# A change to a kernel

A Trainium2 kernel in raw Bass. Each change is traced through the code before it is run; then its result is given, and at the end why.

## The inputs

From the reference program:

~~~python
D_MODEL = 1024
BATCH = 1
SEQ = 512
DEPTH = 2
N_EVEN = (DEPTH + 1) // 2
N_ODD = DEPTH // 2
D_FF = 2816
RMS_EPS = 1e-6
ROPE_THETA = 10000.0
GLA_HEADS = 4
GLA_DK = 64
GLA_DV = 128
GLA_GATE_RANK = 16
GLA_GATE_TAU = 16.0
GLA_CHUNK = 64
POOL_WINDOWS = (2, 4, 8, 16)
POOL_GROUPS = 4
POOL_GROUP_DIM = 128
POOL_DIM = POOL_GROUPS * POOL_GROUP_DIM
ATT_HEADS = 8
ATT_KV_HEADS = 2
ATT_HEAD_DIM = 128
IDX_HEADS = 4
IDX_DIM = 64
TOPK_MAX = 256
Q_BLOCK = 128
EVEN_SIZES = (GLA_HEADS * GLA_DK, GLA_HEADS * GLA_DK, GLA_HEADS * GLA_DV, GLA_HEADS * GLA_DV, GLA_GATE_RANK, POOL_DIM)
EVEN_IN = sum(EVEN_SIZES)
EVEN_SPLITS = tuple(int(s) for s in np.cumsum(EVEN_SIZES)[:-1])
EVEN_MIX = GLA_HEADS * GLA_DV + POOL_DIM
ODD_SIZES = (ATT_HEADS * ATT_HEAD_DIM, ATT_KV_HEADS * ATT_HEAD_DIM, ATT_KV_HEADS * ATT_HEAD_DIM, IDX_HEADS * IDX_DIM, IDX_DIM, IDX_HEADS)
ODD_IN = sum(ODD_SIZES)
ODD_SPLITS = tuple(int(s) for s in np.cumsum(ODD_SIZES)[:-1])
CHUNK = 64
def setup_inputs(seed=0):
    out = dict(first_inputs(seed))
    for name, value in second_inputs(seed + 1).items():
        if name != "x":
            out[name + "_2"] = value
    return out
def setup_inputs(seed=0):
    import zlib
    import numpy as np
    out = dict(_drawn_inputs(seed))
    spreads = {}
    factors = {'ffn1_norm': 3.213,
     'ffn2_norm': 4.175,
     'gla_out_norm': 14.901,
     'pool_scale': 10.645,
     'final_norm': 2.782,
     'ada_b_2': 3.18,
     'a_norm_w_2': 3.113,
     'b_qn_w_2': 8.0,
     'b_kn_w_2': 8.0}
    for name, (base, spread) in spreads.items():
        noise = np.random.default_rng([zlib.crc32(name.encode()), seed]).standard_normal(out[name].shape)
        drawn = base * np.exp(spread * noise) if base else spread * noise
        out[name] = __import__('jax').numpy.asarray(drawn.astype(out[name].dtype))
    for name, factor in factors.items():
        out[name] = (out[name] * factor).astype(out[name].dtype)
    return out
~~~

## The kernel

This version passes the check below. Parts that the changes do not touch are left out, as marked.

~~~python
from contextlib import ExitStack
import concourse.bass as bass
from concourse import mybir
ALU = mybir.AluOpType
ACT = mybir.ActivationFunctionType
AX = mybir.AxisListType
F32 = mybir.dt.float32
F32R = mybir.dt.float32r
I32 = mybir.dt.int32
P = 128
T = 512
D = 1024
# ... lines 13 to 31 left out
FOX_HEADS, FOX_DH = 16, 64
INV_BLOCK = 16
INV_PART = 64
RAW, SPLIT, BANKS = 4, 4, 4
# ... lines 36 to 66 left out
class Steps:
    def __init__(self, sem, names, lead=0):
        self.sem, self.names, self.n, self.lead = sem, list(names), len(names), lead
        self.at = {name: k + 1 + lead for k, name in enumerate(self.names)}
        assert len(self.at) == self.n
        self.next = 0
    def done(self, name):
        assert self.names[self.next % self.n] == name, (name, self.names[self.next % self.n])
        self.next += 1
        return self.sem, 1
    def after(self, name, turn=0):
        return self.sem, turn * self.n + self.at[name]
    def turns_before(self, turn):
        return self.sem, turn * self.n + self.lead
# ... lines 81 to 84 left out
def first_and_second_block(nc, a, out):
    with ExitStack() as ctx:
        def sem(name):
            return ctx.enter_context(nc.semaphore(name))
# ... lines 89 to 108 left out
        sq = [tile(f"sq{k}", 46 + k) for k in range(2)]
# ... lines 110 to 116 left out
        ident, ones, ones64 = sb("ident", P), sb("ones", P), sb("ones64", P)
# ... lines 118 to 129 left out
        eps_c, half_pi, nfox_b, dt_b, neg_a, eps2_c, eps_qk = (small[:, k:k + 1] for k in range(7))
# ... lines 131 to 145 left out
        bank = [ctx.enter_context(nc.psum_tensor(f"bank{k}", [P, T], F32)) for k in range(8)]
# ... lines 147 to 150 left out
        block_done = sem("block_done")
        tile_free = sem("tile_free")
# ... lines 153 to 170 left out
        both_added, three_added, low_added, all_added = (sem(f"{n}_added") for n in ("both", "three", "low", "all"))
# ... lines 172 to 298 left out
        def down_act(act, b0, kts, after, begun=0):
# ... lines 300 to 316 left out
        def down_dve(dve, b0, t0, kts, scale, after=None, begun=0, behind=None):
# ... lines 318 to 443 left out
            def after(k):
                fold_hi(act, gain, k, ready, count0)
                square_act(act, r, k, ready, count0)
            return after
        def fold_dve(dve, gain, run, ready, count0):
            def after(k):
                dve.wait_ge(ready, count0 + k)
                dve.wait_ge(x_hi_done, KT * run + k + 1)
                x = slice(k * T, k * T + T)
                dve.scalar_tensor_tensor(x_lo[:, x], hres[:, x], gain[:, k:k + 1], x_hi[:, x].bitcast(F32),
                                         ALU.mult, ALU.subtract).then_inc(x_ready, 1)
# ... lines 455 to 504 left out
        def ffn_sp(sp, f, wi, wo, behind=None):
            b0, _ = BASE[f"ffn{f}"]
            def own(o, i=0, n=0, raws=0):
# ... lines 508 to 653 left out
        def ffn_dve(dve, f, r, after, first=None, gain=None):
# ... lines 655 to 814 left out
        def seven_pe(pe, f, one):
# ... lines 816 to 842 left out
            pe.sem_inc(block_done, 2 * SEVEN_N)
# ... lines 844 to 848 left out
        def left_act(act, f, n):
# ... lines 850 to 853 left out
            else:
                act.wait_ge(block_done, b - 3 + SPLIT + 1)
            act.activation(w_hi[slot_of(f, 1)][:, RIGHT_H], w_raw[raw_of(b) % RAW][:, LEFT_H], ACT.Copy).then_inc(left_hi, 1)
        def both_act(act, f, n):
# ... lines 858 to 861 left out
            else:
                act.wait_ge(block_done, seven_block(f, 0) - 2 + SPLIT + 1)
            act.activation(w_hi[slot_of(f, 2)][:, LEFT_H], w_both[:], ACT.Copy).then_inc(both_hi, 1)
        def row_act(act, f, n):
# ... lines 866 to 869 left out
            else:
                act.wait_ge(block_done, b - 4 + SPLIT + 1)
            act.activation(w_hi[slot_of(f, 0)][:], w_raw[raw_of(b) % RAW][:], ACT.Copy).then_inc(row_hi, 1)
        def low_act(act, f, n):
# ... lines 874 to 877 left out
            else:
                act.wait_ge(block_done, b - 1 + SPLIT + 1)
# ... lines 880 to 901 left out
        def seven_h_hi(act, f, n):
            act.wait_ge(prod_done, seven_pair(f, n))
            if n == OWN_LAST:
                act.wait_ge(own_lo, 4 * SEVEN.index(f) + 4)
            act.activation(h_hi[:, col(seven_col(SEVEN_AT + n))], prod[(SEVEN_AT + n) % 2][:], ACT.Copy).then_inc(h_hi_done, 1)
        def next_hi(act, f, k):
# ... lines 908 to 911 left out
            act.activation(w_hi[b % SPLIT][:], w_raw[raw_of(b) % RAW][:], ACT.Copy).then_inc(w_hi_done, 1)
        def seven_act(act, f):
# ... lines 914 to 918 left out
            def high(s):
                act.wait_ge(prod_done, pair + s)
                if s == 1:
                    act.wait_ge(own_lo, 4 * SEVEN.index(f) + 3)
# ... lines 923 to 938 left out
            for n in range(SEVEN_N):
                if n + 1 < SEVEN_N:
                    row_act(act, f, n + 1)
                else:
                    act.sem_inc(w_hi_done, 2 * SEVEN_N)
# ... lines 944 to 1010 left out
        def seven_dve(dve, f):
# ... lines 1012 to 1014 left out
            def gate(s):
                o = o0 + 2 * s
                dve.wait_ge(block_done, SPLIT + b0 + o + 1)
                dve.tensor_tensor(gate_s[s][:], bank[(t0 + o) % BANKS][:], rstd[:], ALU.mult).then_inc(tile_free, 1)
            def up(s):
                o = o0 + 2 * s + 1
                dve.wait_ge(block_done, SPLIT + b0 + o + 1)
# ... lines 1022 to 1053 left out
            for n in range(1, SEVEN_N):
# ... lines 1055 to 1063 left out
                else:
                    dve.sem_inc(w_lo_done, 2 * SEVEN_N)
# ... lines 1066 to 1085 left out
            dve.wait_ge(rstd_ones, SEVEN.index(f) + 1)
# ... lines 1087 to 1129 left out
        class Gla:
# ... lines 1131 to 1159 left out
            pool = Steps(sem("gla_pool"), ["ones", "reset"] + [n for g in (3, 2, 1, 0) for n in gla_windows(g)])
# ... lines 1161 to 1179 left out
        def gla_pe(pe, run, r):
            G, s = Gla, Gla.pe
            def project(n, part=None):
                if not part:
                    pe.wait_ge(tile_free, G.t0 + GLA_BLOCKS.index(n) + 1)
                products(pe, gla_block(n), gla_bank(n)[:], x_of(x_hi), x_of(x_lo), range(KT), True, True, part=part, parts=4)
            def v_turned(h):
                pe.wait_ge(*gla_taken(f"v{h}"))
                if h >= 2:
                    pe.wait_ge(*G.act.after(f"vt{h - 2}"))
                for t in range(TT):
                    mm = pe.transpose(bank[4 + h % 2][:, t * P:t * P + P], G.v[h][:, t * P:t * P + P], ident[:])
                mm.then_inc(*s.done(f"vt{h}"))
            def key_values(m):
                pe.wait_ge(*G.act.after(f"vt{2 * m + 1}"))
# ... lines 1195 to 1205 left out
            def scores(h):
                m, r = h // 2, slice(64 * (h % 2), 64 * (h % 2) + 64)
                pe.wait_ge(*(G.dve.after(f"pr{h - 2}") if h >= 2 else G.act.after(f"vt{h + 2}")))
# ... lines 1209 to 1227 left out
            def squares_summed(h):
                pe.wait_ge(*G.act.after(f"sq{h}"))
                pe.wait_ge(*G.dve.after(f"pw{5 - h}" if h >= 2 else f"add1{(6, 5)[h]}"))
                pe.matmul(bank[6 + h % 2][:], ones[:], G.o_sq[h % 2][:], start=True, stop=True).then_inc(*s.done(f"sum{h}"))
# ... lines 1232 to 1301 left out
            def part(q, kts, first, last):
# ... lines 1303 to 1314 left out
                if last:
                    mm.then_inc(block_done, 1)
# ... lines 1317 to 1323 left out
        def gla_act(act, r, after):
# ... lines 1325 to 1330 left out
            for m in range(2):
                gb = par[:, R_GATEB + m:R_GATEB + m + 1]
                act.wait_ge(*G.pe.after(f"z{m}"))
                act.activation(G.zb[m][:], bank[4 + m][:], ACT.Identity, bias=gb).then_inc(*s.done(f"zb{m}"))
                act.activation(G.az[m][:], bank[4 + m][:], ACT.Abs, bias=gb).then_inc(*s.done(f"az{m}"))
            for m in range(2):
                act.wait_ge(*s.after(f"az{m}"))
                act.activation(G.rel[m][:], G.az[m][:], ACT.Exp, scale=-1.0).then_inc(*s.done(f"ez{m}"))
            for m in range(2):
                act.wait_ge(*s.after(f"ez{m}"))
                act.activation(G.az[m][:], G.rel[m][:], ACT.Ln, bias=1.0).then_inc(*s.done(f"lz{m}"))
            split(4)
            for m in range(2):
                tau = 1.0 / GLA_TAU
                act.wait_ge(*G.dve.after(f"rel{m}"))
                act.activation(G.zb[m][:], G.rel[m][:], ACT.Exp, scale=tau).then_inc(*s.done(f"eq{m}"))
                act.activation(G.az[m][:], G.rel[m][:], ACT.Exp, scale=-tau).then_inc(*s.done(f"ek{m}"))
                act.activation(G.e_mid[m], c3(G.cum[m])[:, :, 31], ACT.Exp, scale=tau).then_inc(*s.done(f"e_mid{m}"))
                act.activation(G.e_all[m], c3(G.cum[m])[:, :, 63], ACT.Exp, scale=tau).then_inc(*s.done(f"e_all{m}"))
                act.wait_ge(*G.dve.after(f"end{m}"))
                act.activation(G.e_end[m], G.end[m], ACT.Exp, scale=tau).then_inc(*s.done(f"e_end{m}"))
            split(5)
            split(6)
            def v_copied(h):
                act.wait_ge(*G.pe.after(f"vt{h}"))
                act.activation(gla_v_all[:, :].rearrange("p (t c) -> p t c", c=T)[:, :, h * P:h * P + P],
                               bank[4 + h % 2][:, :].rearrange("p (t c) -> p t c", c=P), ACT.Copy).then_inc(*s.done(f"vt{h}"))
# ... lines 1358 to 1369 left out
            def squares(*heads):
                for h in heads:
# ... lines 1372 to 1374 left out
                    act.activation(G.o_sq[h % 2][:], bank[4 + h % 2][:], ACT.Square).then_inc(*s.done(f"sq{h}"))
                for h in heads:
                    act.activation(G.o_n[h][:], bank[4 + h % 2][:], ACT.Copy, scale=par[:, R_GLAN + h:R_GLAN + h + 1]).then_inc(*s.done(f"oc{h}"))
            def logarithms(*heads):
                for h in heads:
                    act.wait_ge(*G.pe.after(f"sum{h}"))
                    act.activation(G.o_rs[h][:], bank[6 + h % 2][:], ACT.Ln, bias=eps_c, scale=1.0 / P).then_inc(*s.done(f"ln{h}"))
# ... lines 1382 to 1393 left out
            for h in range(4):
                act.wait_ge(*s.after(f"ln{h}"))
                act.activation(G.o_rs[h][:], G.o_rs[h][:], ACT.Exp, scale=-0.5).then_inc(*s.done(f"rs{h}"))
# ... lines 1397 to 1408 left out
        def gla_dve(dve, r, after):
            G, s = Gla, Gla.dve
            def taken(n):
                u = GLA_BLOCKS.index(n)
                split_lo(dve, G.b0 + u + AHEAD)
                dve.wait_ge(block_done, SPLIT + G.b0 + u + 1)
# ... lines 1415 to 1512 left out
            for q in range(KT):
# ... lines 1514 to 1516 left out
                dve.wait_ge(block_done, SPLIT + b + q + 1)
# ... lines 1518 to 1520 left out
        def gla_pool(pool):
            G, s = Gla, Gla.pool
            pool.wait_ge(*gla_taken("a"))
            pool.memset(G.reset[:], 1.0).then_inc(*s.done("ones"))
            pool.wait_ge(*s.after("ones"))
# ... lines 1526 to 1549 left out
        class Dsa:
# ... lines 1551 to 1554 left out
            bias = [tile(f"dsa_bias{t}", 16 + t, dt=F32R) for t in range(TT)]
# ... lines 1556 to 1625 left out
        def dsa_pe(pe, run, r):
# ... lines 1627 to 1631 left out
            def swap(r):
                pe.wait_ge(*dsa_taken(S.ropes.index(r)))
# ... lines 1634 to 1642 left out
            def index(t):
                for h in range(IDX_HEADS):
                    x = slice(64 * (h % 2), 64 * (h % 2) + 64)
                    if t > 1:
                        pe.wait_ge(*S.act.after(f"rl{t - 1}{h}"))
                    pe.matmul(bank[4 + h][:], S.qi[h // 2][x, t * P:t * P + P], S.kk[x, :], start=True, stop=True).then_inc(*s.done(f"is{t}{h}"))
# ... lines 1649 to 1660 left out
            def values_turned():
                for f in range(2):
# ... lines 1663 to 1666 left out
                    mm.then_inc(*s.done(f"vt{f}"))
            def scores(u):
# ... lines 1669 to 1675 left out
                if h == 0:
                    pe.wait_ge(*S.dve.after(f"bias{t}"))
                out = bank[u % 4][:, 0:keys]
                pe.matmul(out, S.q[h][:, t * P:t * P + P], S.k[g][:, 0:keys], start=True, stop=False)
                pe.matmul(out, ident_r[:], S.bias[t][:, 0:keys], start=False, stop=True).then_inc(*H.pe.done(f"s{u}"))
# ... lines 1681 to 1727 left out
        def dsa_act(act, r, after):
# ... lines 1729 to 1731 left out
            def waves(m):
# ... lines 1733 to 1736 left out
                act.activation(S.cos[m][:], S.cos[m][:], ACT.Sin, bias=half_pi, scale=-1.0).then_inc(*s.done(f"cos{m}"))
# ... lines 1738 to 1749 left out
            for d in range(12):
# ... lines 1751 to 1754 left out
                act.wait_ge(block_done, SPLIT + S.b0 + 3 + d + 1)
# ... lines 1756 to 1769 left out
            def values_out(f):
                act.wait_ge(*S.pe.after(f"vt{f}"))
                for t in range(2 * f, 2 * f + 2):
                    act.activation(S.v_tok[:, 2 * t * P:2 * t * P + 2 * P], bank[6 + f][:, (t % 2) * 2 * P:(t % 2) * 2 * P + 2 * P],
                                   ACT.Copy, scale=rs4[:, t:t + 1]).then_inc(*s.done(f"vt{t}"))
# ... lines 1775 to 1798 left out
        def dsa_dve(dve, r, after):
# ... lines 1800 to 1811 left out
            def taken(u, dst):
                split_lo(dve, S.b0 + u + AHEAD)
                dve.wait_ge(block_done, SPLIT + S.b0 + u + 1)
# ... lines 1815 to 1830 left out
            dve.wait_ge(block_done, SPLIT + S.b0 + 1)
            first, own, upper = bank[S.t0 % BANKS], slice(0, 64), slice(64, P)
# ... lines 1833 to 1859 left out
            def largest(n):
# ... lines 1861 to 1864 left out
                else:
                    dve.wait_ge(*s.after(f"bias{t - 1}" if t > 1 else "diag1"))
                dve.max(S.top8, w).then_inc(*s.done(f"top{t}_{k}"))
            def taken_out(n):
# ... lines 1869 to 1872 left out
                if k == DSA_ROUNDS - 1:
                    dve.wait_ge(*s.after(f"out{t}_{k}"))
                    dve.tensor_scalar(S.bias[t][:, 0:dsa_keys(t)], w, TAKEN / 2, NEG, ALU.is_gt, ALU.mult).then_inc(*s.done(f"bias{t}"))
            for d in range(12):
# ... lines 1877 to 1883 left out
                if d == 3:
                    dve.wait_ge(*S.act.after("cos0"))
                    dve.tensor_copy(S.bias[0][:, 0:P], causal_r[:].bitcast(F32)).then_inc(*s.done("bias0"))
# ... lines 1887 to 1954 left out
        class Gdn:
# ... lines 1956 to 1958 left out
            sq, dn_off = ([tile(f"gdn_{n}{h}", k + h) for h in range(2)] for n, k in (("sq", 10), ("dn_off", 12)))
# ... lines 1960 to 1978 left out
            prep_pool = Steps(sem("gdn_prep_pool"), ["gates", "ones", "reset", "zero"])
# ... lines 1980 to 2012 left out
        class GdnNext:
            pe = Steps(sem("gdn_next_pe"), ["sums"])
            act = Steps(sem("gdn_next_act"), ["cw0", "cw1", "cs0", "cw2", "cs1", "sq_q", "sq_k", "cw3", "ss",
# ... lines 2016 to 2025 left out
        class GdnTurn:
            pe = Steps(sem("gdn_pe"), ["kt", "kk", "qk", "vt_0", "vt_1"] + [f"sel{g}" for g in range(4)]
# ... lines 2028 to 2099 left out
        def gdn_pe(pe, run):
# ... lines 2101 to 2107 left out
            def halves(step, *ops):
                pe.sem_inc(G.halves_begun, 1)
# ... lines 2110 to 2126 left out
            def out_tile(at, i, p, q):
# ... lines 2128 to 2131 left out
                for h, n in enumerate(("Oa", "Ob")):
# ... lines 2133 to 2135 left out
                    x, s = slice(q * P, q * P + P), b % SPLIT
# ... lines 2137 to 2139 left out
                    if q == KT - 1:
                        mm.then_inc(block_done, 1)
                if q < KT - 1:
                    mm.then_inc(G.out_done, 1)
            def sums_next(j):
                for u, n in ((0, "q"), (1, "k")):
                    pe.wait_ge(*N.act.after(f"sq_{n}", j))
                    mm = pe.matmul(second(0)[64 * u:64 * u + 64], ones[:, 0:64], G.sq[u][:], start=True, stop=True)
                mm.then_inc(*N.pe.done("sums"))
# ... lines 2149 to 2167 left out
            def turn(j, p, i, at):
# ... lines 2169 to 2191 left out
                four(first(1), kT, G.qT, "qk")
# ... lines 2193 to 2197 left out
                beside("vt")
# ... lines 2199 to 2259 left out
                for h in range(2):
                    act(f"sq_{h}")
                    mm = pe.matmul(first(0)[64 * h:64 * h + 64], ones[:, 0:64], G.W3[h][:], start=True, stop=True)
                mm.then_inc(*H.pe.done("sums"))
                beside("sums")
            gdn_turns(pe, turn)
            at = GdnAt("end")
            def share(q, h, begins):
# ... lines 2268 to 2275 left out
                s = b % SPLIT
# ... lines 2277 to 2281 left out
                if q == KT - 1:
                    mm.then_inc(block_done, 1)
# ... lines 2284 to 2298 left out
        def gdn_act(act, after):
# ... lines 2300 to 2305 left out
            act.activation(G.x[r, :], G.raw[r, :], ACT.Identity, bias=dt_b[r, :]).then_inc(*s.done("x"))
            act.activation(G.ax[r, :], G.raw[r, :], ACT.Abs, bias=dt_b[r, :]).then_inc(*s.done("ax"))
            act.wait_ge(*s.after("ax"))
            act.preload_act_table_set("natural_log_exp_and_others")
            act.activation(G.ex[r, :], G.ax[r, :], ACT.Exp, scale=-1.0).then_inc(*s.done("ex"))
            act.wait_ge(*s.after("ex"))
            act.activation(G.ax[r, :], G.ex[r, :], ACT.Ln, bias=1.0).then_inc(*s.done("ln"))
            act.activation(neg_a[r, :], neg_a[r, :], ACT.Exp).then_inc(*s.done("ea"))
# ... lines 2314 to 2322 left out
            def squares(j, odd, p=None):
                if p is not None:
                    act.wait_ge(*GdnOut.dve.after("lo_1", p))
                for u in range(2):
                    act.wait_ge(*N.act.after(f"cs{u}", j))
                    act.activation(G.sq[u][:], gdn_conv(u, odd)[:], ACT.Square).then_inc(*N.act.done(f"sq_{'qk'[u]}"))
            def sums(j):
                act.wait_ge(*N.pe.after("sums", j))
                act.activation(G.sq[1][:], second(0)[:], ACT.Copy).then_inc(*N.act.done("ss"))
            def roots(j):
                act.wait_ge(*N.act.after("ss", j))
                act.activation(G.sq[0][:], G.sq[1][:], ACT.Ln, bias=eps_qk, scale=scale_qk).then_inc(*N.act.done("ln"))
                a, b = slice(0, 64), slice(64, P)
                act.wait_ge(*N.act.after("ln", j))
                act.activation(G.sq[1][a, :], G.sq[0][b, :], ACT.Exp, scale=-0.5)
                act.activation(G.sq[1][b, :], G.sq[0][b, :], ACT.Exp, scale=-0.5).then_inc(*N.act.done("rs_k"))
                act.wait_ge(*N.act.after("rs_k", j))
                act.activation(G.sq[0][b, :], G.sq[0][a, :], ACT.Exp, scale=-0.5).then_inc(*N.act.done("half_q"))
                act.wait_ge(*N.act.after("half_q", j))
                act.activation(G.sq[0][a, :], G.sq[0][a, :], ACT.Exp, scale=-0.5).then_inc(*N.act.done("rs_q"))
            def gate_rows(j):
                act.wait_ge(G.gb_loaded, j * 32 + 32)
                for h in range(2):
                    act.activation(G.eg_row[h][:], G.gb[h][:], ACT.Exp).then_inc(*N.act.done(f"eg_{h}"))
            def decays(j):
                for h in range(2):
                    act.wait_ge(*N.pool.after(f"db_{h}", j))
                    act.activation(G.dec[h][:], G.dec[h][:], ACT.Exp).then_inc(*N.act.done(f"dec_{h}"))
# ... lines 2351 to 2356 left out
            act.activation(G.eg, G.g, ACT.Exp).then_inc(*s.done("eg"))
# ... lines 2358 to 2364 left out
            sums(0)
# ... lines 2366 to 2368 left out
            act.activation(G.egl, first(0)[:, 0:64], ACT.Exp).then_inc(*s.done("egl"))
# ... lines 2370 to 2373 left out
            act.activation(G.kd, G.diff, ACT.Exp).then_inc(*s.done("kd"))
            for u in (2, 3):
                silu(u, 0, front, 0)
            def spread_roots(p, O):
                a, b, own = slice(0, 64), slice(64, P), (0 if O is GdnEnd else p)
                act.wait_ge(*H.pe.after("sums", p))
                act.activation(G.W5[0][:], first(0)[:], ACT.Ln, bias=eps_c, scale=1.0 / P).then_inc(*O.act.done("ln"))
                act.wait_ge(*O.act.after("ln", own))
                act.activation(G.W5[1][a, :], G.W5[0][b, :], ACT.Exp, scale=-0.5)
                act.activation(G.W5[1][b, :], G.W5[0][b, :], ACT.Exp, scale=-0.5).then_inc(*O.act.done("rs_1"))
                act.wait_ge(*O.act.after("rs_1", own))
                act.activation(G.W5[0][b, :], G.W5[0][a, :], ACT.Exp, scale=-0.5).then_inc(*O.act.done("half_0"))
            def first_root(p, O):
                a, own = slice(0, 64), (0 if O is GdnEnd else p)
                act.wait_ge(*O.act.after("half_0", own))
                act.activation(G.W5[0][a, :], G.W5[0][a, :], ACT.Exp, scale=-0.5).then_inc(*O.act.done("rs_0"))
            def inverse_roots(p):
                O = GdnOut
# ... lines 2392 to 2397 left out
            def high(p):
                for h in range(2):
                    act.wait_ge(*GdnOut.dve.after(f"o_{h}", p))
                    act.activation(G.o_hi[h][:], G.sq[h][:], ACT.Copy).then_inc(*GdnOut.act.done(f"hi_{h}"))
            def turn(j, p, i, at):
                pe, dve, pool, own = ((lambda n, S=S: act.wait_ge(*S.after(n, j))) for S in (H.pe, H.dve, H.pool, H.act))
# ... lines 2404 to 2454 left out
                if more:
                    sums(j + 1)
# ... lines 2457 to 2476 left out
                for h in range(2):
                    pe(f"o{TT - 1}_{h}")
                    run(f"sq_{h}", G.W3[h][:], second(h)[:], ACT.Square)
                for h in range(2):
                    if more:
                        act.wait_ge(*N.pool.after("n_q", j + 1))
                    run(f"oc_{h}", G.sq[h][:], second(h)[:], ACT.Copy, scale=par[:, R_GDNN:R_GDNN + 1])
# ... lines 2484 to 2488 left out
            def end_hi(h):
                act.wait_ge(*E.dve.after(f"o_{h}"))
                act.activation(G.o_hi[h][:], G.sq[h][:], ACT.Copy).then_inc(*E.act.done(f"hi_{h}"))
# ... lines 2492 to 2500 left out
        def gdn_dve(dve):
# ... lines 2502 to 2523 left out
            def scaled_gates():
                for h in range(2):
                    dve.wait_ge(*H.act.after(f"oc_{h}", p))
                    dve.wait_ge(*last.taken(f"z{h}", 0))
                    dve.tensor_tensor(G.sq[h][:], G.sq[h][:], G.zs[h][:], ALU.mult).then_inc(*E.dve.done(f"z_{h}"))
            def share_low(h):
                dve.wait_ge(*E.act.after(f"hi_{h}"))
                dve.tensor_tensor(G.o_lo[h][:], G.sq[h][:], G.o_hi[h][:].bitcast(F32), ALU.subtract).then_inc(*E.dve.done(f"lo_{h}"))
            def scaled_share(h):
                dve.wait_ge(*E.act.after(f"rs_{h}"))
                dve.wait_ge(*E.dve.after(f"z_{h}"))
                dve.tensor_tensor(G.sq[h][:], G.sq[h][:], G.W5[h][:], ALU.mult).then_inc(*E.dve.done(f"o_{h}"))
# ... lines 2536 to 2572 left out
            def normed(p):
                for h in (1, 0):
                    dve.wait_ge(*GdnOut.act.after(f"rs_{h}", p))
                    dve.wait_ge(*H.act.after(f"oc_{h}", p))
                    dve.tensor_tensor(G.sq[h][:], G.sq[h][:], G.W5[h][:], ALU.mult).then_inc(*GdnOut.dve.done(f"on_{h}"))
            def gated(p, gates):
                for h in range(2):
                    dve.wait_ge(*GdnOut.dve.after(f"on_{h}", p))
                    dve.wait_ge(*gates[h])
                    dve.tensor_tensor(G.sq[h][:], G.sq[h][:], G.zs[h][:], ALU.mult).then_inc(*GdnOut.dve.done(f"o_{h}"))
            def low(p):
                for h in range(2):
                    dve.wait_ge(*GdnOut.act.after(f"hi_{h}", p))
                    dve.tensor_tensor(G.o_lo[h][:], G.sq[h][:], G.o_hi[h][:].bitcast(F32), ALU.subtract).then_inc(*GdnOut.dve.done(f"lo_{h}"))
            def turn(j, p, i, at):
                pe, act, pool, own = ((lambda n, S=S: dve.wait_ge(*S.after(n, j))) for S in (H.pe, H.act, H.pool, H.dve))
                odd, more = 1 - gdn_odd(at), at.kind != "last"
                def done(step):
                    return H.dve.done(step)
# ... lines 2592 to 2606 left out
                for h in range(2):
                    own(f"m_{h}")
# ... lines 2609 to 2613 left out
                for h in range(2):
                    pe("qk")
                    dve.wait_ge(*N.act.after(f"dec_{h}", j))
                    tt(f"at_{h}", G.attnT[h][:], first(1)[:], G.dec[h][:], ALU.mult)
                for k in range(GDN_STEPS):
# ... lines 2619 to 2622 left out
                    if k:
                        own(f"tb{k - 1}")
# ... lines 2625 to 2627 left out
                    own(f"ta{k}")
                    tt(f"tb{k}", G.inv[:, :, k + 1:INV_BLOCK], G.inv[:, :, k + 1:INV_BLOCK], G.tmp[:, :, 0:n], ALU.add)
                own(f"tb{GDN_STEPS - 1}")
# ... lines 2631 to 2633 left out
                own("P")
# ... lines 2635 to 2657 left out
                own("hb")
# ... lines 2659 to 2673 left out
                for t in range(TT):
# ... lines 2675 to 2688 left out
                    for h in range(2):
# ... lines 2690 to 2693 left out
                        if t:
                            own(f"s{t - 1}_{h}")
# ... lines 2696 to 2713 left out
        def gdn_pool(pool):
# ... lines 2715 to 2717 left out
            pool.memset(G.reset[:], 1.0).then_inc(*s.done("ones"))
            pool.wait_ge(*s.after("ones"))
# ... lines 2720 to 2722 left out
            def front(j, odd):
# ... lines 2724 to 2729 left out
                for u, n in ((1, "k"), (0, "q")):
                    x = gdn_conv(u, odd)
                    pool.wait_ge(*N.act.after(f"rs_{n}", j))
                    pool.tensor_tensor(x[:], x[:], G.sq[u][:], ALU.mult).then_inc(*N.pool.done(f"n_{n}"))
# ... lines 2734 to 2742 left out
            def turn(j, p, i, at):
# ... lines 2744 to 2754 left out
                tt("eye", G.inv[:, :, :], eye16[:, :].rearrange("p (c i) -> p c i", c=1).to_broadcast(by_chunk),
                   ones[:, 0:1].rearrange("p (c i) -> p c i", c=1).to_broadcast(by_chunk), ALU.mult)
# ... lines 2757 to 2760 left out
                    dve("PT" if p is None else "vb")
                    front(j + 1, 1 - gdn_odd(at))
            gdn_turns(pool, turn)
        class Fox:
            b0, t0 = BASE["fox"]
            f, x, ax, ex, all_ones, cum = (tile(f"fox_{n}", 38 + k if k < 4 else 31 + k) for k, n in enumerate(("f", "x", "ax", "ex", "all_ones", "cum")))
            hi48, c_parts = tile("fox_hi48", 37, dt=F32R), tile("fox_c_parts", 45, dt=F32R)
            q2, q3, k2, k3 = ([tile(f"fox_{n}_{h}", 8 + 2 * k + h, dt=F32R) for h in range(2)] for k, n in enumerate(("q2", "q3", "k2", "k3")))
            q, k, v = (tile(f"fox_{n}", 16 + t) for t, n in enumerate(("q", "k", "v")))
            z, v_tok = [tile(f"fox_z{m}", 19 + m) for m in range(2)], [tile(f"fox_v_tok{m}", (21, 30)[m]) for m in range(2)]
            sq, sd = ([tile(f"fox_{n}{k}", t + k) for k in range(2)] for n, t in (("sq", 31), ("sd", 33)))
            p_all, pT = [tile(f"fox_p{h}", 36 + 3 * h, 3) for h in range(2)], [tile(f"fox_pT{k}", t) for k, t in enumerate((42, 43, 47, 35, 44))]
            gated = tile("fox_gated", 46)
            act = Steps(sem("fox_act"), ["x", "ax", "ex", "ln", "high", "own_high"])
# ... lines 2775 to 2784 stand in the diff
            pe = Steps(sem("fox_turn_pe"), [f"s{u}" for u in units] + [f"t{u}" for u in units] + ["v"])
            act = Steps(sem("fox_turn_act"), [f"ex{u}" for u in units] + [n for u in units for n in [f"pc{u}"] + ["zs"] * (u == 5)] + ["hi"], 2 * 8 + 2)
            dve = Steps(sem("fox_turn_dve"), [n for u in units for n in [f"mx{u}", f"nm{u}"] + [f"ri{u - 1}"] * (u > 0)] + ["ri7", "ga", "lo"], 1)
            pool = Steps(sem("fox_turn_pool"), [f"pn{u}" for u in units])
        FOX_EARLY = AHEAD
        FOX_W, FOX_PAIRS = FOX_HEADS * FOX_DH, FOX_HEADS // 2
        def fox_turns(eng, body):
            with eng.Fori(0, FOX_PAIRS // 2 - 1) as i:
                for m in range(2):
                    body(i * 2 + m, i, m, False)
            for m in range(2):
                body(FOX_PAIRS - 2 + m, FOX_PAIRS // 2 - 1, m, m == 1)
        def fox_block(m, u):
            return Fox.b0 + 1 + 4 * m + u
        def fox_bank(m, u):
            return bank[(Fox.t0 + 1 + 4 * m + u) % BANKS]
        def fox_taken(m, u, i):
            return tile_free, BANKS + Fox.t0 + 1 + 4 * m + u + 1 + i * 8
# ... lines 2803 to 2811 left out
            return Fox.pT[k][:, c:c + T - b * P]
        def fox_rows(h):
            return slice(64 * h, 64 * h + 64), slice(64 - 64 * h, P - 64 * h)
        def fox_sp(sp):
            w, b0 = a["b_w_in_2"][0], Fox.b0
            wf = weight_cols(w, slice(4 * FOX_W, 4 * FOX_W + FOX_HEADS))
            load_parts(sp, b0, 2, tuple((wf, (c, c + FOX_HEADS)) for c in (0, 32, 64, 96)))
            with sp.Fori(0, FOX_PAIRS // 2) as i:
                for m in range(2):
                    for u in range(4):
                        load(sp, fox_block(m, u), weight_cols(w, bass.ds(i * (2 * P) + (u * FOX_W + m * P), P)), i, 8)
            down_sp(sp, a["b_w_out_2"][0], b0 + FOX_P, KT)
        def fox_next_pe(pe, n, j, m, i):
            F, N = Fox, FoxNext
            k, part = divmod(n, 4)
# ... lines 2827 to 2836 stand in the diff
                    mm = pe.transpose(fox_bank(m, 2)[:, t * P:t * P + P], F.v[:, t * P:t * P + P], ident[:])
# ... lines 2838 to 2855 stand in the diff
                    act.wait_ge(*scored)
                for h in range(2):
                    r = fox_rows(h)[0]
                    act.activation(F.q2[h][r, :], F.q[r, :], ACT.Copy).then_inc(*N.act.done(f"q2_{h}"))
                for h in range(2):
                    r, other = fox_rows(h)
                    act.activation(F.q2[h][other, :], F.q[r, :], ACT.Copy).then_inc(*N.act.done(f"qq_{h}"))
            if n == 13:
                act.wait_ge(*N.dve.after("n_k", j))
                for h in range(2):
                    r = fox_rows(h)[0]
                    act.activation(F.k2[h][r, :], F.k[r, :], ACT.Copy).then_inc(*N.act.done(f"k2_{h}"))
            if n == 15:
                act.wait_ge(*N.pe.after("vt", j))
                act.activation(F.v_tok[m % 2][:], fox_bank(m, 2)[:], ACT.Copy).then_inc(*N.act.done("vt"))
        def fox_next_dve(dve, n, j, m, i, scored):
            F, N = Fox, FoxNext
            def take(k, dst):
                dve.wait_ge(block_done, SPLIT + fox_block(m, k) + 1 + i * 8)
                dve.tensor_copy(dst[:], fox_bank(m, k)[:]).then_inc(tile_free, 1)
            def normed(k, x, row):
                n = "qk"[k]
                dve.wait_ge(*N.act.after(f"rs_{n}", j))
                dve.scalar_tensor_tensor(x[:], x[:], par[:, row:row + 1], F.sd[k][:], ALU.mult, ALU.mult).then_inc(*N.dve.done(f"n_{n}"))
            if n % 4 == 1:
                split_lo(dve, fox_block(m, n // 4) + AHEAD, i, 8)
# ... lines 2882 to 2887 stand in the diff
            if n == 10:
                if scored:
                    dve.wait_ge(*scored)
                for h in range(2):
                    other = fox_rows(h)[1]
                    dve.tensor_scalar(F.k3[h][other, :], F.c_parts[other, :].bitcast(F32), fox_pick[other, bass.ds(j * 2 + h, 1)], None,
                                      ALU.mult).then_inc(*N.dve.done(f"cs_{h}"))
            if n == 11:
                for h in range(2):
                    r = fox_rows(h)[0]
                    dve.wait_ge(*N.act.after(f"q2_{h}", j))
                    dve.tensor_tensor(F.q3[h][r, :], F.q[r, :], F.q2[h][r, :].bitcast(F32), ALU.subtract).then_inc(*N.dve.done(f"ql_{h}"))
            if n == 12:
                take(2, F.v)
                normed(1, F.k, R_KN)
            if n == 14:
                for h in range(2):
                    r, other = fox_rows(h)
                    dve.wait_ge(*N.act.after(f"k2_{h}", j))
                    dve.tensor_tensor(F.k2[h][other, :], F.k[r, :], F.k2[h][r, :].bitcast(F32), ALU.subtract).then_inc(*N.dve.done(f"kl_{h}"))
            if n == 15:
                take(3, F.z[m % 2])
        def fox_next_pool(pool, j):
            F, N = Fox, FoxNext
            for h in range(2):
                r = fox_rows(h)[0]
                pool.wait_ge(*N.act.after(f"k2_{h}", j))
                pool.tensor_tensor(F.k3[h][r, :], F.k2[h][r, :].bitcast(F32), ones[r, 0:1].to_broadcast([64, T]), ALU.mult).then_inc(*N.pool.done(f"k3_{h}"))
        def fox_pe(pe, run):
# ... lines 2917 to 2920 left out
            for n in range(4, 16):
                fox_next_pe(pe, n, 0, 0, 0)
            def turn(j, i, m, last):
                def scores(u):
                    h, t = divmod(u, TT)
                    out, keys, x = bank[4 + u % 2], fox_keys(u), slice(t * P, t * P + P)
                    if u == 0:
                        pe.wait_ge(*N.dve.after("kl_1", j))
                        pe.wait_ge(*N.pool.after("k3_1", j))
                        pe.wait_ge(*N.act.after("vt", j))
# ... lines 2931 to 2950 left out
                for n in range(16):
                    if not last:
                        fox_next_pe(pe, n, j + 1, m + 1, i)
# ... lines 2954 to 2961 left out
            def output(q, kts):
                b, out = F.b0 + FOX_P + q, bank[(F.t0 + FOX_P + q) % BANKS]
                for kt in kts:
# ... lines 2965 to 2970 left out
                    pe.matmul(out[:], w_hi[b % SPLIT][:, w], h_hi[:, x], start=kt == 0, stop=False)
                    pe.matmul(out[:], w_hi[b % SPLIT][:, w], h_lo[:, x], start=False, stop=False)
                    mm = pe.matmul(out[:], w_lo[b % SPLIT][:, w], h_hi[:, x], start=False, stop=kt == KT - 1)
                if kts[-1] == KT - 1:
                    mm.then_inc(block_done, 1)
# ... lines 2976 to 2982 left out
        def fox_act(act, after):
            F, N, H, s = Fox, FoxNext, FoxTurn, Fox.act
            act.sem_inc(H.act.sem, H.act.lead)
            project_act(act, F.b0, 1)
            act.preload_act_table_set("natural_log_exp_and_others")
            def forget():
                r = slice(0, P)
                act.wait_ge(tile_free, BANKS + F.t0 + 1)
                act.activation(F.x[r, :], F.f[r, :], ACT.Identity, bias=nfox_b[r, :]).then_inc(*s.done("x"))
                act.activation(F.ax[r, :], F.f[r, :], ACT.Abs, bias=nfox_b[r, :]).then_inc(*s.done("ax"))
                act.wait_ge(*s.after("ax"))
                act.activation(F.ex[r, :], F.ax[r, :], ACT.Exp, scale=-1.0).then_inc(*s.done("ex"))
                act.wait_ge(*s.after("ex"))
                act.activation(F.ax[r, :], F.ex[r, :], ACT.Ln, bias=1.0).then_inc(*s.done("ln"))
            def sums():
                act.wait_ge(*F.dve.after("cum"))
                act.activation(F.c_parts[:], F.cum[:], ACT.Copy, scale=-(FOX_DH ** 0.5)).then_inc(*s.done("high"))
                act.activation(F.hi48[:], F.cum[:], ACT.Copy, scale=-(FOX_DH ** 0.5)).then_inc(*s.done("own_high"))
            for n in range(16):
                fox_next_act(act, n, 0, 0, 0, None)
                if n == 5:
                    forget()
                if n == 9:
                    sums()
            def turn(j, i, m, last):
                act.preload_act_table_set("natural_log_exp_and_others")
                for n in range(16):
                    if not last and n < 8:
                        fox_next_act(act, n, j + 1, m + 1, i, H.pe.after("s7", j))
                    if n < 8:
                        act.wait_ge(*H.dve.after(f"nm{n}", j))
                        act.activation(fox_p(n), bank[4 + n % 2][:, 0:fox_keys(n)], ACT.Exp, bias=nmax[:, n:n + 1],
                                       scale=FOX_DH ** -0.5, accum_out=rowsum[:, n:n + 1]).then_inc(*H.act.done(f"ex{n}"))
                    else:
# ... lines 3017 to 3020 left out
                        if not last:
                            fox_next_act(act, n, j + 1, m + 1, i, H.pe.after("s7", j))
                        if last and u == 2:
                            split_hi(act, F.b0 + FOX_P + AHEAD)
                        if u == 5:
                            act.wait_ge(*fox_taken(m, 3, i))
# ... lines 3027 to 3031 left out
        def fox_dve(dve, after):
# ... lines 3033 to 3035 left out
            dve.sem_inc(H.dve.sem, 1)
            for n in range(16):
                fox_next_dve(dve, n, 0, 0, 0, None)
                if n == 8:
# ... lines 3040 to 3042 left out
                    dve.wait_ge(*F.pool.after("ones"))
                    dve.tensor_tensor_scan(F.cum[r, :], F.all_ones[r, :], F.x[r, :], 0.0, ALU.mult, ALU.add).then_inc(*s.done("cum"))
                if n == 9:
                    for h in range(2):
                        other = fox_rows(h)[1]
                        one = ones[other, 0:1].to_broadcast([64, T])
                        fill = dve.tensor_tensor(F.q3[h][other, :], one, one, ALU.mult)
                    fill.then_inc(*s.done("ones"))
                    dve.wait_ge(*F.act.after("own_high"))
                    for q in (32, 96):
                        low = dve.scalar_tensor_tensor(F.c_parts[q:q + 32, :], F.cum[q:q + 32, :], -(FOX_DH ** 0.5), F.hi48[q:q + 32, :].bitcast(F32),
# ... lines 3054 to 3056 left out
            def turn(j, i, m, last):
# ... lines 3058 to 3064 left out
                for n in range(16):
                    if n < 8:
# ... lines 3067 to 3069 left out
                        dve.tensor_scalar(nmax[:, n:n + 1], rowsum[:, n:n + 1], -FOX_DH ** -0.5, None, ALU.mult).then_inc(*H.dve.done(f"nm{n}"))
# ... lines 3071 to 3081 left out
        def fox_pool(pool):
            F, H = Fox, FoxTurn
            pool.wait_ge(tile_free, resid("gdn") + KT - 1)
            pool.memset(F.all_ones[:], 1.0).then_inc(*F.pool.done("ones"))
# ... lines 3086 to 3146 left out
        def start_pool(pool):
# ... lines 3148 to 3157 left out
            pool.sem_inc(rows_zeroed, 1)
# ... lines 3159 to 3161 left out
            step(pool.memset(ones[:], 1.0))
# ... lines 3163 to 3167 left out
            for t, v in ((ones64, 0.0), (swap128, 0.0), (swap64, 0.0), (not_above, 0.0),
                         (in_block, 1.0), (off_block, 1.0)):
                step(pool.memset(t[:], v))
            for r in (slice(0, 64), slice(64, P)):
                step(pool.memset(ones64[r, r], 1.0))
# ... lines 3173 to 3196 left out
        def start_pe(pe):
            pe.sem_inc(block_done, SPLIT)
# ... lines 3199 to 3225 left out
        def start_dve(dve):
            dve.sem_inc(w_lo_done, RAW)
            dve.sem_inc(tile_free, BANKS)
            dve.sem_inc(ada_added, 1)
            dve.sem_inc(ada_summed, 4)
            dve.sem_inc(ada_taken, 2)
            dve.wait_ge(rows_zeroed, 1)
            dve.memset(eps_c, EPS)
# ... lines 3234 to 3255 left out
        def constants_dve(dve):
            dve.wait_ge(consts_made, consts_total[1])
            dve.tensor_copy(ident_r[:], ident[:])
            dve.tensor_copy(ones_r[:], ones[:])
# ... lines 3260 to 3273 left out
        def end_act(act, r):
            gain = par[:, R_FINAL2:R_FINAL2 + KT]
            def after(k):
                if k == KT - 1:
                    act.activation(small[:, 72 + r % 8:73 + r % 8], eps_c, ACT.Sqrt)
                act.wait_ge(tile_free, resid("fox") + k)
                x = slice(k * T, k * T + T)
                if k == KT - 1:
                    square_act(act, r, k, tile_free, resid("fox"))
                act.activation(y_T[:, x], hres[:, x], ACT.Copy, scale=gain[:, k:k + 1]).then_inc(out_normed, 1)
                if k < KT - 1:
                    square_act(act, r, k, tile_free, resid("fox"))
# ... lines 3286 to 3429 left out
~~~

## The check

Each version is built for the chip and then run in the instruction-level simulator with its race detector on. The run must end, and the outputs must be finite and agree with the reference within bounds. A version can fail by a data race, a semaphore race, a deadlock, NaN or inf, wrong values, a read of memory that it has not written, or a refusal by the build. The simulator fills memory that was never written with NaN and refuses most reads of bytes that still belong to an earlier tile.

## Change 1, to the kernel above

~~~diff
--- before.py
+++ after.py
@@ -2775,10 +2775,11 @@
             dve = Steps(sem("fox_dve"), ["log_f", "cum", "ones", "parts"])
             pool = Steps(sem("fox_pool"), ["ones"])
         class FoxNext:
-            pe = Steps(sem("fox_next_pe"), ["sum_q", "sum_k", "vt"])
-            act = Steps(sem("fox_next_act"), ["sq_q", "ln_q", "rs_q", "sq_k", "q2_0", "q2_1", "qq_0", "qq_1", "ln_k", "rs_k", "k2_0", "k2_1", "vt"])
+            pe = Steps(sem("fox_next_pe"), ["sums", "vt"])
+            act = Steps(sem("fox_next_act"), ["sq_q", "sq_k", "ln_0", "ln_1", "rs_q", "q2_0", "q2_1", "qq_0", "qq_1", "rs_k", "k2_0", "k2_1", "vt"])
             dve = Steps(sem("fox_next_dve"), ["n_q", "cs_0", "cs_1", "ql_0", "ql_1", "n_k", "kl_0", "kl_1"])
             pool = Steps(sem("fox_next_pool"), ["k3_0", "k3_1"])
+            sums_begun = sem("fox_sums_begun")
         FOX_UNITS = 2 * TT
         class FoxTurn:
             units = range(2 * TT)
@@ -2827,10 +2828,15 @@
             if part == 0:
                 pe.wait_ge(tile_free, F.t0 + 1 + 4 * m + k + 1 + i * 8)
             products(pe, fox_block(m, k), fox_bank(m, k)[:], x_of(x_hi), x_of(x_lo), range(KT), True, True, i, 8, part, 4)
-            if n in (7, 11):
-                k = (7, 11).index(n)
-                pe.wait_ge(*N.act.after(f"sq_{'qk'[k]}", j))
-                pe.matmul(fox_bank(m, k)[:], ones64[:], F.sq[k][:], start=True, stop=True).then_inc(*N.pe.done(f"sum_{'qk'[k]}"))
+            if n == 8:
+                pe.wait_ge(*fox_taken(m, 1, i))
+                pe.wait_ge(*N.act.after("sq_k", j))
+                pe.sem_inc(N.sums_begun, 1)
+                for k in range(2):
+                    for h in range(2):
+                        own, other = fox_rows(h)
+                        mm = pe.matmul(fox_bank(m, h)[other if k else own, :], ones[own, 0:64], F.sq[k][own, :], start=True, stop=True)
+                mm.then_inc(*N.pe.done("sums"))
             if n == 14:
                 pe.wait_ge(*fox_taken(m, 2, i))
                 for t in range(TT):
@@ -2838,18 +2844,25 @@
                 mm.then_inc(*N.pe.done("vt"))
         def fox_next_act(act, n, j, m, i, scored):
             F, N = Fox, FoxNext
+            if n == 8:
+                act.wait_ge(*N.pe.after("sums", j))
+                for h in range(2):
+                    act.activation(F.sq[h][:], fox_bank(m, h)[:], ACT.Ln, bias=eps_c, scale=1.0 / FOX_DH).then_inc(*N.act.done(f"ln_{h}"))
             if n % 4 == 0:
                 split_hi(act, fox_block(m, n // 4) + AHEAD, i, 8)
-            if n in (5, 9):
-                k = (5, 9).index(n)
-                act.wait_ge(*fox_taken(m, k, i))
-                act.activation(F.sq[k][:], (F.q, F.k)[k][:], ACT.Square).then_inc(*N.act.done(f"sq_{'qk'[k]}"))
-            if n in (8, 11):
-                k = (8, 11).index(n)
-                act.wait_ge(*N.pe.after(f"sum_{'qk'[k]}", j))
-                act.activation(F.sd[k][:], fox_bank(m, k)[:], ACT.Ln, bias=eps_c, scale=1.0 / FOX_DH).then_inc(*N.act.done(f"ln_{'qk'[k]}"))
-                act.wait_ge(*N.act.after(f"ln_{'qk'[k]}", j))
-                act.activation(F.sd[k][:], F.sd[k][:], ACT.Exp, scale=-0.5).then_inc(*N.act.done(f"rs_{'qk'[k]}"))
+            if n == 5:
+                act.wait_ge(*fox_taken(m, 0, i))
+                act.activation(F.sq[0][:], F.q[:], ACT.Square).then_inc(*N.act.done("sq_q"))
+            if n == 7:
+                act.wait_ge(block_done, SPLIT + fox_block(m, 1) + 1 + i * 8)
+                act.activation(F.sq[1][:], fox_bank(m, 1)[:], ACT.Square).then_inc(*N.act.done("sq_k"))
+            if n in (9, 11):
+                k = (9, 11).index(n)
+                act.wait_ge(*N.act.after("ln_1", j))
+                for h in range(2):
+                    own, other = fox_rows(h)
+                    root = act.activation(F.sd[k][own, :], F.sq[h][other if k else own, :], ACT.Exp, scale=-0.5)
+                root.then_inc(*N.act.done(f"rs_{'qk'[k]}"))
             if n == 10:
                 act.wait_ge(*N.dve.after("n_q", j))
                 if scored:
@@ -2882,6 +2895,7 @@
             if n == 4:
                 take(0, F.q)
             if n == 8:
+                dve.wait_ge(*N.act.after("sq_k", j))
                 take(1, F.k)
             if n == 9:
                 normed(0, F.q, R_QN)
~~~

### Trace

1. The diff, in order.
- `FoxNext`: `pe` becomes `["sums", "vt"]`; `act` is reordered and renamed, still 13 names; a semaphore `fox_sums_begun` is added.
- `fox_next_pe`: the two full sums at n = 7 and 11 become four 64×64 matmuls at n = 8 into `fox_bank(m, 0)` and `fox_bank(m, 1)`.
- `fox_next_act`: two Ln at n = 8 into `F.sq`; Square of q at 5 (SBUF) and of k at 7 (straight from PSUM); half-partition Exp at 9 and 11 into `F.sd`.
- `fox_next_dve`: a wait on `sq_k` before `take(1, F.k)`.

2. Are names issued in list order? ScalarE issues `sq_q` at 5, `sq_k` at 7, `ln_0` and `ln_1` at 8, `rs_q` at 9, `q2_0 q2_1 qq_0 qq_1` at 10, `rs_k` at 11, `k2_0 k2_1` at 13, `vt` at 15. That is the list, so within turn j the values are 13j+1 to 13j+13. TensorE issues `sums` at 8 and `vt` at 14, giving 2j+1 and 2j+2. The `done` assertion holds. No printed line asks for `sum_q`, `sum_k`, `ln_q` or `ln_k` any more.

3. Does the sum land in the right rows? `fox_rows(0)` gives own 0:64, other 64:128; `fox_rows(1)` gives own 64:128, other 0:64. The matmuls are:
- k=0, h=0: q rows 0:64 into bank(m,0) rows 0:64.
- k=0, h=1: q rows 64:128 into bank(m,1) rows 64:128.
- k=1, h=0: k rows 0:64 into bank(m,0) rows 64:128.
- k=1, h=1: k rows 64:128 into bank(m,1) rows 0:64.

All 128 rows of both banks are written before Ln reads them whole. Each weight `ones[own, 0:64]` shares its start partition with its moving operand, and both operands are fp32 (`ones` is set to 1.0 everywhere by `pool.memset(ones[:], 1.0)`). Output starts 0 and 64 are legal column positions.

4. Do row tiles collide in a bank? The Trainium skill's PSUM page says TensorE writes from different row tiles of one tiling mode to one bank × quadrant at the same time raise a collision. Here bank(m,0) is written only from row tile 0 and bank(m,1) only from row tile 64, since the bank index is h. Two matmuls in one bank differ only in column tile. Their `start=True` clears quadrants 0–1 and 2–3 separately, and nothing accumulates. The open group of block 2 is in bank(m,2), outside those zero regions.

5. Does the root reach the right head? Ln puts bank(m,h) into `F.sq[h]`. At n = 9, `sd[0][0:64]` comes from `sq[0][0:64]` and `sd[0][64:128]` from `sq[1][64:128]`: q head 0 and q head 1. At n = 11, `sd[1][0:64]` comes from `sq[0][64:128]` and `sd[1][64:128]` from `sq[1][0:64]`: k head 0 and k head 1. Scale is still 1/64 with `eps_c`. Squaring k from the bank uses the same fp32 values that `take` copies. The arithmetic matches the old block-diagonal sum.

6. Is bank(m,1) safe among three engines? TensorE closes block 1 in its last part at n = 7. ScalarE waits `block_done, SPLIT + fox_block(m, 1) + 1 + i * 8`, the same value `take` uses for k=1, then reads. VectorE waits `sq_k` before reading, so the two reads of the bank are ordered. TensorE waits `fox_taken(m, 1, i)` = `BANKS + F.t0 + 1 + 4m + 1 + 1 + 8i`, which also covers `take(0)`, since VectorE takes 0 at n = 4. Both banks are drained before the sums are written.

7. Can later products overwrite unread sums? The next products to bank(m,0) come at n = 0 of the following turn. Their `tile_free` wait does not cover ScalarE's Ln. However TensorE waits `fox_taken(m, 2, i)` at n = 14, and VectorE's `take(2, F.v)` at n = 12 comes after its wait on `rs_q` at n = 9, which follows both Ln. Bank(m,1)'s Ln has moved from n = 11 to n = 8, and bank(m,0)'s stays at n = 8, so no dependence there has become later.

8. Is `F.sq` reuse ordered? TensorE waits `sq_k`, which also counts `sq_q`, before reading both. Ln overwrites both only after `sums`, which sits on the fourth matmul; the TensorE page says MATMULs complete in program order. Exp waits `ln_1` and so sees both Ln results, a real read-after-write fence. In the next turn, Square overwrites `F.sq` after ScalarE has waited `n_k` at n = 13, and `n_k` waited for `rs_k`, the end of the last read.

9. Is `F.sd` complete when `rs_q` fires? Only the second half's Exp increments. ScalarE's queue is strict FIFO in the skill, and the first half's Exp is ahead in it; `roots` in the printed kernel gives an identical pair one increment. The old `F.sd` contents were read by `normed`, and ScalarE's waits on `n_q` at 10 and `n_k` at 13 order the next write after them.

10. Deadlock in the prologue? TensorE n = 8 needs `take(1)` (VectorE n = 8), which needs `sq_k` (ScalarE n = 7), which needs block 1, done at TensorE n = 7. ScalarE n = 7 comes after `forget()` at n = 5, whose wait is on the f tile. ScalarE n = 8 now waits `sums` ahead of `split_hi(block 2 + AHEAD)`. The sums need only part 0 of block 2, whose high split was issued at n = 4 or earlier for AHEAD ≥ 1, with its low split at n = 5 or earlier. VectorE runs `cum` after `take(1)`; ScalarE waits for `cum` in `sums()` at n = 9, after issuing `rs_q`, which VectorE needs at n = 9. No cycle.

11. Deadlock in a turn? ScalarE calls `fox_next_act(7)` before `nm7`; it needs only TensorE n = 7. The step list puts every `s` before every `t`, so scores belong to the first half. VectorE reaches n = 8 after `nm7`; what it may do first is `ri7`, needing `ex7`, which ScalarE issues without the sums. ScalarE at n = 8 may wait on `t0`, whichever side of `fox_next_pe(8)` it stands; TensorE's new waits need ScalarE only up to n = 7. The exact lines are left out, yet no shown dependency closes a loop. The last turn skips all this.

12. What of `pe.sem_inc(N.sums_begun, 1)`? It has one incrementer and no waiter, so no wait can be met wrongly; `G.halves_begun` is incremented the same way. It is not used as a completion signal. The total number of semaphores cannot be formed from the printed lines.

13. Is the earlier write of `F.sq[1]` (slot 32, n = 7 rather than 9) safe against previous tenants? It follows block 1's products, which read the normalised input made after the preceding block's residual. The slot's last GDN user is not printed. `F.sq[0]` in slot 31 was already written as early as n = 5, so the move adds little exposure.

14. Weighing: names, row mapping, banks and waits all close. The riskiest new access is ScalarE's PSUM read of bank(m,1) beside VectorE's copy, closed by `dve.wait_ge(*N.act.after("sq_k", j))`. Remaining doubt is in the unprinted turn order and the semaphore total. The forecast is a pass.

Verdict before the run: it passes the check (chance of passing: 86 in 100).

### Result

The version passed the check. It also gave the right result on a Trainium2 chip.

## Why change 1 passed

A near version failed with a data race:

~~~text
PsumBankConflict: PSUM bank conflict (core 0): Activation READ(bank3) and the earlier DVE READ(bank3) both use PSUM bank 3, partitions 0-31, and nothing orders them: the earlier instruction is DVE instruction #2234 and engine Activation is only synchronized with DVE instructions through #2232.
Prior Instruction I-12160 : DVE TensorCopy wait:S[block_done]>=392 out=[dt.float32@fox_k_265_set:[[512, 128], [1, 512]]] in=[dt.float32@bank3_set:[[512, 128], [1, 512]]]  update:S[tile_free]++1
[cut]
~~~

From that version to this one:

~~~diff
--- before.py
+++ after.py
@@ -2896,4 +2896,5 @@
                 take(0, F.q)
             if n == 8:
+                dve.wait_ge(*N.act.after("sq_k", j))
                 take(1, F.k)
             if n == 9:
~~~

The easiest place to break is the bank of `fox_bank(m, 1)`. ScalarE now squares k straight from PSUM at n = 7, after `act.wait_ge(block_done, SPLIT + fox_block(m, 1) + 1 + i * 8)`. `take(1, F.k)` waits for the same count, so `block_done` releases both readers together and orders neither against the other. `dve.wait_ge(*N.act.after("sq_k", j))`, placed before `take(1, F.k)`, puts the copy behind the Square.

The near version lacks only that line. Its message names the VectorE TensorCopy from bank3 into `fox_k`, waiting `block_done`>=392, and an Activation READ of bank3 with nothing between them. The Activation instruction is cut; it is likely the `sq_k` Square, because the Ln on that bank comes after `sums`, and `sums` waits `fox_taken(m, 1, i)`, which the copy itself advances.

The deciding rule is in the message and in the Trainium skill's PSUM page: ScalarE and VectorE may not be on one bank × quadrant at once, two reads included.

The four sums stay apart by row tile: `fox_bank(m, h)` is written only from the rows `own` of head h. TensorE also waits for `take(1)` and `sq_k` before writing them.

The trace in hindsight. The forecast was right. Step 6 decided it: it found the two readers released by one `block_done` count and closed the pair with the `sq_k` wait; the near version's message confirms that danger. Step 4 closed the row-tile collision from the skill's rule.



Step 11 rested on left-out lines of `turn`, step 12 on a semaphore total that cannot be formed, and step 13 on the unprinted last user of slot 32, where "adds little exposure" was a guess. The pass settles for the checker that the build fits, no wait closes a cycle, and the earlier writes race with nothing. The chip run showed a right result; it does not by itself prove each ordering.

To carry over. When a change makes a second engine read a PSUM bank directly, check that a semaphore orders it against the engine that already reads the bank; a shared wait on the matmul's completion does not, even for two reads.
